# A change to a kernel

A Trainium2 kernel in Tile. Each change is traced through the code before it is run; then its result is given, and at the end why.

## The inputs

From the reference program:

~~~python
D_MODEL = 1024
BATCH = 1
SEQ = 256
DEPTH = 2
HEAD_DIM = 64
DIL_PATTERNS = ((128, 1), (512, 4), (2048, 16))
DIL_HEADS = 4
N_DIL_SUB = DIL_HEADS * len(DIL_PATTERNS)
DIL_QKV = N_DIL_SUB * HEAD_DIM
DIL_OUT = DIL_HEADS * HEAD_DIM
DIL_BLOCK = 64
WIN_HALF = 128
WIN_BLOCK = 128
WIN_Q = D_MODEL
WIN_Q_HEADS = WIN_Q // HEAD_DIM
WIN_KV_HEADS = 4
WIN_KV = WIN_KV_HEADS * HEAD_DIM
N_BRANCH = 2
SPLITS = (DIL_QKV, 2 * DIL_QKV, 3 * DIL_QKV,
          3 * DIL_QKV + WIN_Q, 3 * DIL_QKV + WIN_Q + WIN_KV, 3 * DIL_QKV + WIN_Q + 2 * WIN_KV)
IN_COLS = 3 * DIL_QKV + WIN_Q + 2 * WIN_KV + N_BRANCH * D_MODEL
N_EXPERTS = 16
CAPACITY_FACTOR = 2
D_EXPERT = 1024
RMS_EPS = 1e-6
NEG_INF = -1e30
DEPTH_2 = 1
CTX_LEN = 256
GRID_W = 64
EPS = 1e-6
HG_HEADS = 4
HG_DK = 128
HG_DV = 128
HG_KDIM = HG_HEADS * HG_DK
HG_WIDTH = HG_HEADS * HG_DV
CHUNK = 32
HY_WIDTH = 512
HY_SHORT = 3
HY_EMB = 33
HY_FILTER_HIDDEN = 64
HY_FILTER_SCALE = 0.05
HY_DECAY_TARGET = 1e-2
N_GROUPS = 4
def setup_inputs(seed=0):
    out = dict(first_inputs(seed))
    for name, value in second_inputs(seed + 1).items():
        if name != "x":
            out[name + "_2"] = value
    return out
def setup_inputs(seed=0):
    import zlib
    import numpy as np
    out = dict(_drawn_inputs(seed))
    spreads = {}
    factors = {'norm_mix': 3.988,
     'b_gate': 3.061,
     'sink_logit': 21.448,
     'norm_final': 3.023,
     'ctx_2': 7.644,
     'c_ctx_2': 8.0,
     'ada_b_2': 3.36,
     'norm1_g_2': 4.618,
     'norm2_g_2': 3.179,
     'hgrn_lb_2': 7.467,
     'hgrn_norm_g_2': 8.0,
     'hy_conv_b_2': 8.0,
     'hy_filt_b1_2': 6.34,
     'hy_filt_freq1_2': 8.0,
     'hy_filt_b2_2': 5.881,
     'hy_filt_freq2_2': 8.0,
     'hy_d_2': 2.736,
     'moe_router_g_b_2': 21.634,
     'moe_router_e_b_2': 38.272}
    for name, (base, spread) in spreads.items():
        noise = np.random.default_rng([zlib.crc32(name.encode()), seed]).standard_normal(out[name].shape)
        drawn = base * np.exp(spread * noise) if base else spread * noise
        out[name] = __import__('jax').numpy.asarray(drawn.astype(out[name].dtype))
    for name, factor in factors.items():
        out[name] = (out[name] * factor).astype(out[name].dtype)
    return out
~~~

## The kernel

This version passes the check below. Parts that the changes do not touch are left out, as marked.

~~~python
from contextlib import ExitStack, nullcontext
from itertools import islice
import numpy as np
import concourse.bass as bass
import concourse.tile as tile
from concourse import mybir
F = mybir.dt.float32
FR = mybir.dt.float32r
I32 = mybir.dt.int32
AF = mybir.ActivationFunctionType
OP = mybir.AluOpType
AX = mybir.AxisListType
PSUM = bass.MemoryType.PSUM
T, D = 256, 1024
KD = D // 128
L = 2
NE, CAP = 16, 32
EPS = 1e-6
PW = 2048
BIG = -1e33
HG = 4
NG, EG, CAP2 = 4, 8, 32
NE2 = NG * EG
FE = 512
TWO_PI = (6.28125, 0.00193500518798828125, 3.01991598196e-07)
MAGIC = 12582912.0
class Core:
    def __init__(self, ctx, tc, A):
        self.tc, self.nc, self.A = tc, tc.nc, A
        self.const = ctx.enter_context(tc.tile_pool(name="const", bufs=1))
        self.sb = ctx.enter_context(tc.tile_pool(name="sb", bufs=1))
        self.ps = ctx.enter_context(tc.tile_pool(name="ps", bufs=1, space=PSUM))
        self.flip = self.nsplit = self.nchunk = 0
        self.after = nullcontext
        self.idle, self.pre = (), []
    def load(self, name, shape, dt=F):
        t = self.const.tile(shape, dt, name=name)
        self.nc.sync.dma_start(out=t, in_=self.A[name])
        return t
    def chunk(self, src, parts=1):
        t = self.sb.tile([128, PW], F, name="w", tag="W", bufs=PLACES)
        n = src.shape[1] // parts
        for i in range(parts):
            self.sent = self.nc.sync.dma_start(out=t[:, i * n:(i + 1) * n], in_=src[:, i * n:(i + 1) * n])
        return t
    def next_chunk(self, src, parts=1):
        return self.pre.pop(0) if self.pre else self.chunk(src, parts)
    def fetch(self, out, src):
        with self.tc.issue_after(self.sent.ins):
            self.sent = self.nc.sync.dma_start(out=out, in_=self.A[src] if isinstance(src, str) else src)
    def bank(self, tag):
        return self.ps.tile([128, 512], F, name=tag, tag=tag, bufs=BANKS[tag])
    def t(self, shape, name, bufs=1, tag=None, dt=F):
        tag = tag or name
        if tag in WHOLE:
            tag, bufs = "W", PLACES
        return self.sb.tile(shape, dt, name=name, tag=tag, bufs=bufs)
    def copy(self, out, in_, scale=None, eng=None):
        if eng is None:
            eng = self.flip
            self.flip ^= 1
        if eng:
            if scale is None:
                self.nc.scalar.activation(out, in_, AF.Copy)
            else:
                self.nc.scalar.activation(out, in_, AF.Identity, scale=scale)
        elif scale is None:
            self.nc.vector.tensor_copy(out, in_)
        else:
            self.nc.vector.tensor_scalar(out, in_, scale, None, op0=OP.mult)
    def split(self, src):
        nc, n = self.nc, self.nsplit
        self.nsplit += 1
        hi = self.t([128, 512], "wh", 3, dt=FR)
        lo = self.t([128, 512], "wl", 3, dt=FR)
        self.hi = nc.scalar.activation(hi, src, AF.Copy)
        (nc.gpsimd if n in self.idle or n % 4 == 3 else nc.vector).tensor_tensor(lo, src, hi.bitcast(F), OP.subtract)
        return hi, lo
    def split_to(self, hi, lo, src, scale=None):
        nc = self.nc
        if scale is None:
            nc.scalar.activation(hi, src, AF.Copy)
            nc.vector.tensor_tensor(lo, src, hi.bitcast(F), OP.subtract)
        else:
            nc.scalar.activation(hi, src, AF.Identity, scale=scale)
            nc.vector.scalar_tensor_tensor(lo, src, scale, hi.bitcast(F), op0=OP.mult, op1=OP.subtract)
    def turn(self):
        return self.tc.issue_after(self.hi.ins)
    def mm3(self, out, l, r, start, stop):
        mm = self.nc.tensor.matmul
        mm(out, lhsT=l[0], rhs=r[0], start=start, stop=False)
        mm(out, lhsT=l[0], rhs=r[1], start=False, stop=False)
        mm(out, lhsT=l[1], rhs=r[0], start=False, stop=stop)
    def col_blocks(self, *args):
        for _ in self.col_steps(*args):
            pass
    def col_steps(self, w, nk, x, emit, b0=0):
        p = None
        for g in range(w.shape[1] // 512):
# ... lines 100 to 108 left out
            yield
    def row_blocks(self, *args):
        for _ in self.row_steps(*args):
            pass
    def row_steps(self, ws, x, emit, tag):
        p = [self.bank(tag), self.bank(tag)]
        k, nk = 0, sum(w.shape[1] for w in ws) // 512
# ... lines 116 to 123 left out
        for tt in range(2):
            emit(tt, p[tt])
    def rstd(self, src, n=D, dve=True, tag="P"):
        nc = self.nc
        ss = self.t([128, 2, 2], "ss", 2)
# ... lines 129 to 141 left out
        return r
    def normed(self, src):
        hn = self.t([128, 2, D], "hn")
        rs = self.rstd(src)
        self.nc.vector.tensor_scalar(hn[:, 0, :], src[:, 0, :], rs[:, 0:1], None, op0=OP.mult)
        self.nc.scalar.activation(hn[:, 1, :], src[:, 1, :], AF.Identity, scale=rs[:, 1:2])
        return hn
    def transposed(self, hn, emit, kbs=range(0, KD, 2), banks=("tp",)):
        for kb in kbs:
            p = self.bank(banks[kb // 2 % len(banks)])
            for j in range(2):
                for tt in range(2):
                    self.nc.tensor.transpose(p[:, j * 256 + tt * 128:j * 256 + tt * 128 + 128],
                                             hn[:, tt, (kb + j) * 128:(kb + j + 1) * 128], self.ident)
            for j in range(2):
                emit(kb + j, p[:, j * 256:(j + 1) * 256])
    def pair(self, name):
        return [self.t([128, KD, T], name + i, tag="hT" + i, dt=FR) for i in "ab"]
class Quarters:
    shape = (128, PW)
    def __init__(self, tiles):
        self.tiles = tiles
    def __getitem__(self, at):
        i, o = divmod(at[1].start, 512)
        return self.tiles[i][:, o:o + at[1].stop - at[1].start]
class Ahead:
    def __init__(self, K, h):
        self.K, self.h = K, h
        self.steps = self.run()
    def start(self):
        K = self.K
        self.x = K.pair("hT")
        self.qk = [K.t([128, 8, T], n) for n in ("qa", "qb")]
        self.V = K.t([128, 2, 1024], "V")
        self.Ga, self.Gb = K.t([128, 8, T], "Ga", tag="G"), K.t([128, 8, T], "Gb", tag="hgw")
        self.raw = K.t([128, 8, T], "raw", tag="x")
    def dest(self, j):
        for t, n, o in ((self.qk[0], 4, 0), (self.qk[1], 2, 0), (self.raw, 4, 0), (self.qk[1], 1, 4), (self.Ga, 4, 0), (self.Gb, 4, 0)):
            if j < n:
                return t[:, o + 2 * j:o + 2 * j + 2, :]
            j -= n
    def turned(self, q):
        K, x = self.K, self.x
        K.transposed(self.h, lambda kb, p: K.split_to(x[0][:, kb, :], x[1][:, kb, :], p, K.gmix[:, 1, kb:kb + 1]),
                     (2 * q,))
    def keep(self, q, to, p):
        if q == 0:
            self.K.copy(to, p)
        else:
            self.K.nc.vector.tensor_add(to, p, to)
    def pairs(self, q, c, done=None):
        K, x = self.K, self.x
# ... lines 194 to 207 left out
    def rows(self, q, done=None):
        K, x = self.K, self.x
        w = K.chunk(K.A["wk"][q, 4])
        for c in range(2):
            s = [K.split(w[:, (2 * kk + c) * 512:(2 * kk + c + 1) * 512]) for kk in range(2)]
            for tt in range(2):
                p = K.bank("mm")
                sl = slice(tt * 128, (tt + 1) * 128)
                for kk in range(2):
                    K.mm3(p, (x[0][:, 2 * q + kk, sl], x[1][:, 2 * q + kk, sl]), s[kk], kk == 0, kk == 1)
                to = self.V[:, tt, c * 512:(c + 1) * 512]
                self.keep(q, to, p)
                if done:
                    done(tt, to)
                yield
    def run(self):
        for q in range(3):
            if q == 0:
                self.start()
            self.turned(q)
            for c in range(5):
                yield from self.pairs(q, c)
            yield from self.rows(q)
HEAD = ((1, 3), (0, 3))
WHOLE = {"x", "hTa", "hTb", "qa", "qb", "qc", "V", "G", "hgw", "hn", "ob"}
PLACES = 21
NP = 4
SMALL = {"P": NP, "PT": NP, "wh": 3, "wl": 3, "oa": 2}
BANKS = {"mm": 2, "sc": 2, "tp": 2, "acc": 2}
SLOPE_A = [2.0 ** (-8.0 * (i + 1) / 12) for i in range(12)]
SLOPE_B = [2.0 ** (-8.0 * (i + 1) / 16) for i in range(16)]
def natural(ap):
    return ap.rearrange("p (c b a) -> p a b c", a=4, b=4)
def permuted(ap):
    return ap.rearrange("p (a b c) -> p a b c", a=4, b=4)
def weave(*streams):
    streams = [[g, n, 0.0] for g, n in streams]
    while streams:
        s = min(streams, key=lambda s: s[2])
        if next(s[0], StopIteration) is StopIteration:
            streams.remove(s)
        s[2] += 1.0 / s[1]
def mixer(K, h, l, ada, first=None, ahead=None):
    nc, A = K.nc, K.A
    if ahead:
        x = ahead.x
        ahead.turned(3)
    else:
        w_in = iter(A["w_in"])
        K.idle = range(K.nsplit + HEAD[l][0], K.nsplit + HEAD[l][1])
        x = K.pair("hT")
        K.transposed(h, lambda kb, p: K.split_to(x[0][:, kb, :], x[1][:, kb, :], p, K.gmix[:, l, kb:kb + 1]),
# ... lines 260 to 267 left out
    R = qk[1][:, 6, :]
# ... lines 269 to 273 left out
    else:
        V = K.t([128, 2, 1024], "V")
        Ga, Gb = K.t([128, 8, T], "Ga", tag="G"), K.t([128, 8, T], "Gb", tag="hgw")
    oa = [K.t([128, 2, T], f"oa{i}", 2, tag="oa", dt=FR) for i in range(2)]
    def emit_qd(b, p):
        if b < 6:
            nc.vector.scalar_tensor_tensor(qd[b], p, K.qsc[:, b:b + 1], R, op0=OP.mult, op1=OP.mult)
        else:
            nc.vector.tensor_mul(qd[b], p, R)
# ... lines 283 to 344 left out
    def ttr(P, s, neg, slope, init, m):
        nc.vector.tensor_tensor_reduce(P, s, neg, slope, init, OP.add, OP.max, m)
    def dilated():
        for pair in range(2):
            po = pos[pair]
            for tt in range(2):
                q = slice(tt * 128, tt * 128 + 128)
                PTs = []
                for half in range(2):
# ... lines 354 to 359 left out
                    P = K.t([128, 512], "P", NP)
                    m = K.t([128, 4], "m", 3)
                    ttr(P[:, :256], p[:, :256], K.negd[:, 512 + tt * 256:768 + tt * 256], SLOPE_A[s], -1e30, m[:, 0:1])
                    ttr(P[:, 256:384], p[:, 256:384], K.negd[:, 1024:1152], SLOPE_A[4 + s], m[:, 0:1], m[:, 1:2])
                    ttr(P[:, 384:], p[:, 384:], K.negd[:, 1152:1280], SLOPE_A[8 + s], m[:, 1:2], m[:, 2:3])
                    soften(P.unsqueeze(1), 1, m[:, 2:3])
                    pt = K.bank("tp")
                    for j in range(4):
                        nc.tensor.transpose(pt[:, j * 128:(j + 1) * 128], P[:, j * 128:(j + 1) * 128], K.ident)
                    PT = K.t([128, 512], "PT", NP)
                    K.copy(PT, pt)
                    PTs.append(PT)
                    yield
                for j, (g, kt) in enumerate(((0, 0), (0, 1), (1, tt), (2, tt))):
                    for half in range(2):
                        c = (4 * g + 2 * pair + half) * 64
                        nc.tensor.matmul(po[half * 64:half * 64 + 64, q], lhsT=V[:, kt, c:c + 64],
                                         rhs=PTs[half][:, j * 128:(j + 1) * 128], start=(j == 0), stop=(j == 3))
            K.split_to(oa[0][:, pair, :], oa[1][:, pair, :], po)
    ob = (K.t([128, 8, T], "ob0", tag="hn", dt=FR), K.t([128, 8, T], "ob1", tag="ob", dt=FR))
    def window():
        for pair in range(8):
            po = pos[pair % 2]
            PTs = []
            for half in range(2):
                kv = pair // 4 * 2 + half
                hd = 4 * kv + pair % 4
                hq = slice(half * 64, half * 64 + 64)
                p = K.bank("sc")
                P = K.t([128, 512], "P", NP)
                m = K.t([128, 4], "m", 3)
                sk = K.sink[:, l, hd:hd + 1].to_broadcast([128, 2])
                for tt in range(2):
                    sl = slice(tt * 256, (tt + 1) * 256)
                    q = QS[half][:, pair, tt * 128:(tt + 1) * 128]
                    nc.tensor.matmul(p[:, sl], lhsT=q, rhs=KK[:, half, kv // 2, :], start=True, stop=False)
                    nc.tensor.matmul(p[:, sl], lhsT=q[hq], rhs=KL[hq, kv // 2, :], start=False, stop=True)
                    ttr(P[:, sl], p[:, sl], K.negd[:, sl], SLOPE_B[hd], sk[:, tt:tt + 1], m[:, tt:tt + 1])
                soften(P.rearrange("p (t k) -> p t k", t=2), 2, m[:, :2], sk)
                pt = K.bank("tp")
                for kt in range(2):
                    for tt in range(2):
                        nc.tensor.transpose(pt[:, kt * 256 + tt * 128:kt * 256 + tt * 128 + 128],
                                            P[:, tt * 256 + kt * 128:tt * 256 + kt * 128 + 128], K.ident)
                PT = K.t([128, 512], "PT", NP)
                K.copy(PT, pt)
                PTs.append(PT)
                yield
            for kt in range(2):
                for half in range(2):
                    c = 768 + (pair // 4 * 2 + half) * 64
                    nc.tensor.matmul(po[half * 64:half * 64 + 64, :T], lhsT=V[:, kt, c:c + 64],
                                     rhs=PTs[half][:, kt * 256:(kt + 1) * 256], start=(kt == 0), stop=(kt == 1))
            K.split_to(ob[0][:, pair, :], ob[1][:, pair, :], po)
    def project_w():
        if ahead:
            yield from late[1]
            yield from islice(late2, 3)
            return
        for c in range(5):
            K.col_blocks(K.chunk(next(w_in)), KD, x, emit_qw, 2 * c)
            yield
    def gates():
        if ahead:
            yield from late2
            yield from ahead.pairs(3, 3, done)
            yield from ahead.pairs(3, 4, done)
            return
        for c in range(8):
            def emit(b, p):
                nc.vector.tensor_mul((Ga if b < 8 else Gb)[:, b % 8, :], p, R)
            K.col_blocks(K.chunk(next(w_in)), KD, x, emit, 2 * c)
            yield
    QS = [K.t([128, 8, T], "q0", tag="qc", dt=FR), K.t([128, 8, T], "q1", tag="x", dt=FR)]
    kx = K.t([128, 8, T], "kx", tag="x", dt=FR)
    KK, KL = kx[:, 0:4, :].rearrange("p (x j) t -> p x j t", x=2), kx[:, 4:6, :]
    pos = K.bank("acc").rearrange("p (i t) -> p i t", i=2)
    pos = [pos[:, i] for i in range(2)]
    late2 = ahead and ahead.pairs(3, 2, done)
    weave((project_w(), 5), (dilated(), 8))
    weave((gates(), 8), (islice(ada, 5), 5), (window(), 20))
    def opened(G, b, p, i):
        with K.tc.issue_after(last[-1].ins), K.turn():
            nc.scalar.activation(G[:, b, :], G[:, b, :], AF.Sigmoid, bias=K.bgate[:, l, i + b:i + b + 1])
        nc.vector.tensor_mul(G[:, b, :], p, G[:, b, :])
    K.col_blocks(K.chunk(A["w_a"][l]), 2, oa, lambda b, p: opened(Ga, b, p, 0))
    mT = K.pair("mT")
    def merge(b, p):
        opened(Gb, b, p, 8)
        nc.gpsimd.tensor_add(Ga[:, b, :], Ga[:, b, :], Gb[:, b, :])
        K.split_to(mT[0][:, b, :], mT[1][:, b, :], Ga[:, b, :])
    for c in range(4):
        K.col_blocks(K.chunk(A["w_b"][l, c]), KD, ob, merge, 2 * c)
    for c in range(2):
        def add(tt, p):
            hs = h[:, tt, c * 512:(c + 1) * 512]
            nc.vector.tensor_add(hs, p, hs)
        K.row_blocks([K.chunk(A["w_o"][l, 2 * c + i]) for i in range(2)], mT, add, ("sc", "mm")[c])
        yield
def ada(K, rd):
    nc = K.nc
    p = K.bank("acc")
    for k in range(KD):
        w = K.chunk(K.A["ada"][rd, k])
        with K.after():
            for j in range(4):
                nc.tensor.matmul(p[32 * j:32 * j + 32, :], lhsT=K.cs32[:, k, :],
                                 rhs=w[:, j * 512:(j + 1) * 512], start=(k == 0), stop=(k == KD - 1),
                                 tile_position=(0, 32 * j))
        yield
    ms = K.t([128, 512], "ms", NP, tag="PT")
    nc.vector.tensor_copy(ms, p)
    q = K.bank("tp")
    for b in range(4):
        nc.tensor.transpose(q[:, b * 128:(b + 1) * 128], ms[:, b * 128:(b + 1) * 128], K.ident)
    qv = q.rearrange("p (b j r) -> p j b r", b=4, j=4)
    for j in range(4):
        o = 16 * rd + 4 * j
        nc.vector.tensor_tensor(K.mod[:, o:o + 4, :], qv[:, j, :, 0:2],
                                K.adab[:, o:o + 4].unsqueeze(2).to_broadcast([128, 4, 2]), OP.add)
    if rd == 0:
        nc.vector.tensor_scalar(K.A1, K.mod[:, 8:16, :], 1.0, None, op0=OP.add)
        nc.vector.tensor_tensor(K.A1, K.A1, K.g12[:, 0, :].unsqueeze(2).to_broadcast([128, KD, 2]), OP.mult)
    else:
        nc.vector.scalar_tensor_tensor(K.A2, K.mod[:, 24:32, 0], 1.0, K.g12[:, 1, :], op0=OP.add, op1=OP.mult)
    yield
def ada_gate(K, g):
    nc = K.nc
    p = K.bank("acc")
    for c in range(4):
        w = K.chunk(K.A["ada"][2, 4 * g + c])
        with K.after():
            for j in range(4):
                nc.tensor.matmul(p[32 * j:32 * j + 32, :], lhsT=K.cs32[:, 2 * c + j // 2, :],
                                 rhs=w[:, j * 512:(j + 1) * 512], start=(c == 0), stop=(c == 3),
                                 tile_position=(0, 32 * j))
    gb = K.t([128, 512], "gb", NP, tag="P")
    K.fetch(gb, K.A["gtb"][g])
    K.ms = K.t([128, 512], "ms", tag="wr")
    nc.vector.tensor_add(K.ms, p, gb)
def spread_gate(K, g):
    nc = K.nc
    if g == 0:
        K.gt = K.t([128, PW], "gt", tag="x").rearrange("p (a b) -> p a b", a=2)
    for c in range(2):
        q = K.bank("tp")
        sel = K.t([128, 128], "sel", 2, tag="Ge")
        nc.vector.memset(sel, 0.0)
        for i in (c, 2 + c):
            nc.vector.memset(sel[32 * i:32 * i + 1, :], 1.0)
        nc.tensor.matmul(q, lhsT=sel, rhs=K.ms, start=True, stop=True)
        K.copy(K.gt[:, g, c * 512:(c + 1) * 512], q)
def first_loads(K):
    nc, A = K.nc, K.A
    K.negd = K.t([128, 1280], "negd", tag="cA")
    nc.sync.dma_start(out=K.negd, in_=A["negd"])
    K.sink, K.bgate = K.load("sink", [128, L, 16]), K.load("bgate", [128, L, 16])
    K.gffn = K.load("gffn", [128, L, KD])
    K.wr = K.t([128, L, KD, 32], "wr")
    nc.sync.dma_start(out=K.wr, in_=A["wr"])
    K.iota, K.fold = K.load("iota", [128, CAP2 + 1]), K.load("fold", [128, 96])
    ada_setup(K)
    K.hgn, K.cw, K.hyd = K.load("hgn", [128, 1]), K.load("cw", [128, 4, 12]), K.load("hyd", [128, 4])
    K.br2 = K.load("br2", [128, 36])
def ada_setup(K):
    nc = K.nc
    cv = K.load("cv", [128, KD, 2])
    K.adab = K.load("adab", [128, 32])
    K.g12 = K.load("g12", [128, 2, KD])
    cs = K.const.tile([128, KD, 2], F, name="cs")
    nc.scalar.activation(cs, cv, AF.Silu)
    K.cs32 = K.t([128, KD, 32], "cs32")
    nc.vector.tensor_copy(K.cs32.rearrange("p k (r v) -> p k r v", v=2), cs.unsqueeze(2).to_broadcast([128, KD, 16, 2]))
    K.mod = K.const.tile([128, 32, 2], F, name="mod")
    K.A1 = K.const.tile([128, KD, 2], F, name="A1")
    K.A2 = K.const.tile([128, KD], F, name="A2")
    K.B1, K.B2 = K.mod[:, 0:8, :], K.mod[:, 16:24, 0]
def route(K, h, wr, ne, gain):
    nc = K.nc
    hT = K.t([128, KD, T], "hTr", tag="hn")
    w = 128 // ne
    n = KD // w
# ... lines 542 to 553 left out
        K.routed = nc.tensor.matmul(q[:, tt * ne:(tt + 1) * ne], lhsT=lT[:, tt * 128:(tt + 1) * 128],
                         rhs=K.fold[:, :ne] if ne == 32 else K.fold[:, 32:], start=True, stop=True)
    K.logits = q
    yield
def scaled_tokens(K, h, rs, t, behind):
    for c in range(2):
        sl = slice(c * 512, (c + 1) * 512)
        for tt in range(2):
            with K.tc.issue_after(behind.ins):
                K.nc.scalar.activation(t[:, tt, sl], h[:, tt, sl], AF.Identity, scale=rs[:, tt:tt + 1])
    return t
def experts(K, h, l, mix, ada, prep, ahead=None):
    nc, A = K.nc, K.A
# ... lines 567 to 587 left out
        sent = nc.tensor.transpose(p[:NE, tt * 128:(tt + 1) * 128], aff[:, tt, :], K.ident)
    K.after = lambda: K.tc.issue_after(sent.ins)
    tk = [K.t([128, 512], "tk", 2, tag="oa") for _ in range(2)]
    affN, wk, wk2, pre = (t[:NE, i * T:(i + 1) * T] for t in tk for i in range(2))
# ... lines 592 to 603 left out
    hn = scaled_tokens(K, h, rs, K.t([128, 2, D], "ht2", tag="hTb"), ex)
# ... lines 605 to 621 left out
    nc.vector.tensor_copy(st.rearrange("p a b -> p (a b)"), p[:, :2 * NE])
    K.after = nullcontext
    ohs, xTs = [], []
    def gather(g):
        oh = K.t([128, 2, 8, CAP], "oh", 2, tag="oa")
        for tt in range(2):
            nc.vector.tensor_tensor(oh[:, tt], st[:, tt, 8 * g:8 * g + 8].unsqueeze(2).to_broadcast([128, 8, CAP]),
                                    K.iota[:, 1:CAP + 1].unsqueeze(1).to_broadcast([128, 8, CAP]), OP.is_equal)
        xT = K.t([128, KD, T], "xT", tag="qa" if g else "hTa")
        ohs.append(oh)
        xTs.append(xT)
        return gather_x(K, xT, hn, oh, K.gffn[:, l])
    ga = gather(0)
    own = ("hn", "ob") if ahead else ("G", "V")
    ws = [K.chunk(A["w_eg"][l, i // KD, i % KD]) for i in range(PLACES - 2)]
    hid, Ge = [], []
    gw = K.t([128, 4], "gw4")
    for e in range(NE):
        if e == 2:
            for _ in gather(1):
                pass
        oh, xT = ohs[e // 8], xTs[e // 8]
        gu = K.bank("mm")
        for k in range(KD):
            if e >= 4 and k % 3 == 2:
                next(prep, None)
            next(ga, None)
            w = ws.pop(0) if ws else K.chunk(A["w_eg"][l, e, k])
            for j in range(4):
                nc.tensor.matmul(gu[32 * j:32 * j + 32, :], lhsT=xT[:, k, (e % 8) * CAP:(e % 8 + 1) * CAP],
# ... lines 652 to 656 left out
        if e % 8 == 0:
            hid.append(K.t([128, 8, 4, 64], "hid", tag=own[e // 8]))
        gs = K.t([128, 512], "gs", NP, tag="P")
        K.copy(gs, gu)
# ... lines 661 to 667 left out
        if e % 8 == 7:
            p, q = K.bank("tp"), K.bank("acc")
            for y in range(2):
# ... lines 671 to 677 left out
                for x in range(4):
                    nc.vector.tensor_copy(gw[32 * x:32 * x + 32, e // 8 * 2 + y:e // 8 * 2 + y + 1],
                                          q[32 * x:32 * x + 32, 4 * y + x:4 * y + x + 1])
            Ge.append(K.t([128, 2, T], "Ge4", 2, tag="oa", dt=FR))
            K.copy(Ge[-1].rearrange("p a b -> p (a b)"), p)
    def add(q, y, yd):
        p = K.bank("sc")
        for tt in range(2):
            for i in range(2):
                nc.tensor.matmul(p[:, tt * T:(tt + 1) * T], lhsT=Ge[y // 2][:, y % 2, tt * 128:(tt + 1) * 128],
                                 rhs=yd[:, i], start=(i == 0), stop=(i == 1))
        hs = h[:, :, q * T:(q + 1) * T]
        nc.vector.tensor_add(hs, p.rearrange("p (t c) -> p t c", t=2), hs)
    late = None
    for q in range(4):
        for y in range(NE // 4):
            ws = [K.chunk(A["w_ed"][l, q, 4 * y + x]) for x in range(4)]
            dn = K.bank("acc")
            for fb in range(8):
                for x in range(4):
                    e = 4 * y + x
                    hh, f = divmod(fb, 4)
                    nc.tensor.matmul(dn[32 * x:32 * x + 32, :T], lhsT=hid[e // 8][:, e % 8, f, hh * 32:hh * 32 + 32],
                                     rhs=ws[x][:, fb * T:(fb + 1) * T], start=(fb == 0), stop=(fb == 7),
                                     tile_position=(0, 32 * x))
            if late:
                add(*late)
            yd = K.t([128, 2, T], "yd", NP, tag="PT", dt=FR)
            K.split_to(yd[:, 0], yd[:, 1], dn[:, :T], gw[:, y:y + 1])
            late = (q, y, yd)
            if ahead and q:
                for _ in islice(ahead.steps, (6, 6, 6, 5)[y]):
                    pass
                add(*late)
                late = None
            elif not ahead:
                next(prep, None)
    if late:
        add(*late)
def gather_x(K, xT, hn, oh, gain, bias=None):
    nc = K.nc
    for kb in range(KD):
        p = K.bank("sc")
        for tt in range(2):
            nc.tensor.matmul(p[:, :T], lhsT=hn[:, tt, kb * 128:(kb + 1) * 128],
                             rhs=oh[:, tt].rearrange("p a b -> p (a b)"), start=(tt == 0), stop=(tt == 1))
        if bias is None:
            K.copy(xT[:, kb, :], p[:, :T], gain[:, kb:kb + 1])
        else:
            nc.scalar.activation(xT[:, kb, :], p[:, :T], AF.Identity, bias=bias[:, kb:kb + 1], scale=gain[:, kb:kb + 1])
        yield
def prep(K):
    yield from long_filter(K)
    yield from context(K)
def context(K):
    nc, A = K.nc, K.A
    lbp = K.load("lbp", [128, 2, 8])
    lb = K.const.tile([128, 8], F, name="lb")
    oml = K.const.tile([128, 8], F, name="oml")
    mx = K.const.tile([128, 8], F, name="lbm")
    ex = K.const.tile([128, 2, 8], F, name="lbe")
# ... lines 739 to 745 left out
    K.lb, K.oml = lb, oml
# ... lines 747 to 756 left out
    K.S0 = s0[:, :1024].rearrange("p (d h v) -> p d h v", d=2, h=HG)
    K.row = s0[:, 1024:]
    vc = K.t([128, 2, 512], "vc", tag="hTb")
    ws = [K.chunk(A["w2v"][c]) for c in range(2)]
# ... lines 761 to 803 left out
    nc, A = K.nc, K.A
# ... lines 805 to 809 left out
    def sine(p, nb):
        a = K.t([128, 512], "P", NP)
        n = K.t([128, 512], "PT", NP)
        a, n, n2 = a[:64, :T], n[:64, :T], n[:64, T:]
        nc.vector.tensor_scalar(a, p, fr[:, nb:nb + 1], fr[:, nb + 1:nb + 2], op0=OP.add, op1=OP.mult)
        nc.vector.tensor_scalar(n, a, 0.15915494309189535, MAGIC, op0=OP.mult, op1=OP.add)
        nc.vector.tensor_scalar(n2, n, MAGIC, None, op0=OP.subtract)
        for c in TWO_PI:
            nc.vector.scalar_tensor_tensor(a, n2, -c, a, op0=OP.mult, op1=OP.add)
        nc.vector.tensor_scalar(a, a, 3.1415925, -3.1415925, op0=OP.min, op1=OP.max)
        nc.scalar.activation(a, a, AF.Sin)
        return a
# ... lines 822 to 830 left out
    dec, hs = K.t([128, 4, 512], "dec", tag="hgw"), K.t([128, 4, 512], "hs", tag="x")
# ... lines 832 to 844 left out
    K.KS = K.t([128, 2, 2, 512], "KS", tag="ob")
# ... lines 846 to 853 left out
def token_mixer(K, h):
    nc, A, tc = K.nc, K.A, K.tc
    sc = K.t([128, 2, D], "sincos", tag="V")
    K.fetch(sc, "sincos")
    gf = K.t([128, D], "gf", tag="qc")
# ... lines 859 to 865 left out
    hn = K.normed(h)
    x = K.pair("hT")
    def emit_h(kb, p):
        t = K.t([128, T], "ht", NP, tag="PT")
        nc.scalar.activation(natural(t), permuted(p), AF.Identity, bias=K.B1[:, kb, 0:1], scale=K.A1[:, kb, 0:1])
        nc.vector.tensor_copy(x[0][:, kb, :], t)
        nc.vector.tensor_tensor(x[1][:, kb, :], t, x[0][:, kb, :].bitcast(F), OP.subtract)
    K.transposed(hn, emit_h)
    cb = K.t([128, 5, 256], "cb", tag="cA")
    K.small = cb[:, 4]
    K.tri, K.rmask, K.bmask = cb[:, 0], cb[:, 1:3], cb[:, 3].bitcast(I32).rearrange("p (d t) -> p d t", d=2)
# ... lines 877 to 887 left out
    def emit_z(b, p):
        d, hd = divmod(b, 4)
        nc.scalar.activation(k_[d][:, hd, :], p, AF.Sigmoid, scale=-1.0)
        last.append(nc.scalar.activation(b_[d][:, hd, :], p, AF.Sigmoid))
    def project(*parts):
        for name, n, emit in parts:
            for c in range(n):
                yield from K.col_steps(K.chunk(A[name][c]), KD, x, emit, 2 * c)
    def project_qv():
        yield from project(("w2q", 2, lambda b, p: nc.vector.tensor_copy(q_[:, b, :], p)))
        yield from K.row_steps([K.chunk(A["w2v"][c]) for c in range(2)], x,
                               lambda tt, p: nc.vector.tensor_copy(v[:, tt, :], p), "sc")
# ... lines 900 to 920 left out
    def emit_hy(b, p):
        u = hy[b // 4][:, b % 4, :]
        nc.scalar.activation(u, p, AF.Identity, scale=K.cw[:, 1, b:b + 1], bias=K.cw[:, 3, b:b + 1])
        nc.vector.scalar_tensor_tensor(u[:, 1:], p[:, :T - 1], K.cw[:, 0, b:b + 1], u[:, 1:], op0=OP.mult, op1=OP.add)
        nc.vector.scalar_tensor_tensor(u[:, :T - 1], p[:, 1:], K.cw[:, 2, b:b + 1], u[:, :T - 1],
                                       op0=OP.mult, op1=OP.add)
        if b // 4 == 1:
            nc.gpsimd.tensor_mul(hy[0][:, b % 4, :], hy[0][:, b % 4, :], u)
    def hyena():
# ... lines 930 to 942 left out
        Y = K.t([128, 2, 2, 512], "Y", tag="hn")
        for ft in range(2):
            U = []
# ... lines 946 to 972 left out
        K.yb = y
    oo = [K.bank("acc"), K.bank("acc")]
    def hgrn():
# ... lines 976 to 1028 left out
        S = [K.S0[:, d].rearrange("p a b -> p (a b)") for d in range(2)]
# ... lines 1030 to 1083 left out
    def both():
        yield from hyena()
        yield from hgrn_out()
# ... lines 1087 to 1092 left out
    def opened(G, b, p):
        if b % 2 == 0:
            with tc.issue_after(last[-1].ins), K.turn():
                nc.scalar.activation(G[:, b:b + 2, :], G[:, b:b + 2, :], AF.Sigmoid)
        nc.vector.tensor_mul(G[:, b, :], p, G[:, b, :])
    for c in range(2):
        K.col_blocks(K.chunk(A["w2a"][c]), 4, ya, lambda b, p: opened(Ga, b, p), 4 * c)
    spread_gate(K, 0)
    mT = K.pair("mT")
    def merge(b, p):
        opened(Gb, b, p)
        t = K.t([128, T], "mt", NP, tag="P")
        nc.gpsimd.tensor_tensor(permuted(t), natural(Ga[:, b, :]), natural(Gb[:, b, :]), OP.add)
        K.split_to(mT[0][:, b, :], mT[1][:, b, :], t)
    for c in range(2):
        K.col_blocks(K.chunk(A["w2b"][c]), 4, yb, merge, 4 * c)
    for c in range(2):
        def add(tt, p):
            t1 = K.t([128, 512], "P", NP)
            nc.vector.tensor_mul(t1, p, K.gt[:, 0, c * 512:(c + 1) * 512])
            hs = h[:, tt, c * 512:(c + 1) * 512]
            (nc.vector if tt else nc.gpsimd).tensor_add(hs, hs, t1)
        ws = [K.chunk(A["w2o"][c, i]) for i in range(2)]
        if c == 0:
            K.wr = K.t([128, KD, 64], "wr2", tag="wr")
            K.fetch(K.wr, "wr2")
        K.row_blocks(ws, mT, add, ("sc", "mm")[c])
        yield
def moe(K, h, mix):
    nc, A, tc = K.nc, K.A, K.tc
    next(mix)
    br = K.t([128, 64], "brs")
    p = K.bank("tp")
    for k in range(KD):
        bb = K.t([128, 128], "bb", 2, tag="Ge")
        nc.vector.tensor_copy(bb, K.B2[:, k:k + 1].to_broadcast([128, 128]))
        nc.tensor.matmul(p[:, :64], lhsT=bb, rhs=K.wr[:, k, :], start=(k == 0), stop=(k == KD - 1))
    nc.vector.tensor_add(br[:, :36], p[:, :36], K.br2)
    rt = route(K, h, K.wr, 64, K.A2)
    next(rt)
    next(rt)
    for _ in mix:
        next(rt)
    q = K.logits
    rs = K.rstd(h, dve=False, tag="oa")
    K.after = lambda: tc.issue_after(K.routed.ins)
    ada_gate(K, 1)
    K.after = nullcontext
    R = K.t([128, 3, 2, NE2], "rt", tag="cs32")
    cmb, msk, slot = R[:, 0], R[:, 1], R[:, 2]
# ... lines 1143 to 1148 left out
    pre, eq, el, m8, s1, s2 = s[:, :, 4:8], s[:, :, 8:12], s[:, :, 16:24], s[:, :, 24:32], s[:, :, 32:40], s[:, :, 40:48]
    def over(a, n):
        return a.unsqueeze(2).to_broadcast([128, 2, n])
# ... lines 1152 to 1158 left out
    nc.vector.scalar_tensor_tensor(eq, pre, 1.0, eq, op0=OP.is_equal, op1=OP.mult)
# ... lines 1160 to 1186 left out
    nc.vector.tensor_reduce(pg, pre, axis=AX.X, op=OP.add)
# ... lines 1188 to 1196 left out
    nc.vector.tensor_tensor(s2, s2, over(den, EG), OP.mult)
    nc.vector.tensor_tensor(cmb.rearrange("p t (g e) -> p t g e", g=NG),
                            s2.unsqueeze(2).to_broadcast([128, 2, NG, EG]), eb, OP.mult)
    hs = [K.t([128, 2, D], f"ht{i}", tag=n, dt=FR) for i, n in enumerate(("hTb", "hn"))]
    for tt in range(2):
        for c in range(2):
            sl = slice(c * 512, (c + 1) * 512)
            K.split_to(hs[0][:, tt, sl], hs[1][:, tt, sl], h[:, tt, sl], rs[:, tt:tt + 1])
    mi = K.t([128, 1], "mi", dt=I32)
    most = K.t([128, 1], "most")
    p = K.bank("tp")
    nc.tensor.matmul(p[:, 0:32], lhsT=K.tri[:, 128:], rhs=msk[:, 0], start=True, stop=False)
    nc.tensor.matmul(p[:, 0:32], lhsT=K.tri[:, 128:], rhs=msk[:, 1], start=False, stop=True)
    nc.vector.tensor_reduce(most, p[:, 0:32], axis=AX.X, op=OP.max)
    nc.vector.tensor_copy(mi, most)
    K.pre = [K.chunk(A["w2eg"][2 * i + x, c]) for i in range(2) for c in range(4) for x in range(2)]
    K.pre.append(K.chunk(A["w2ed"][0, 0]))
    K.gf = K.t([128, D], "gf2", tag="cA")
    K.fetch(K.gf, "gfin2")
    moe_round(K, h, hs, cmb, slot, spread_gate)
    n = nc.values_load(mi[0:1, 0:1], min_val=0, max_val=T)
    with tc.If(n > CAP2):
        with tc.For_i(0, T // CAP2 - 1, 1):
            nc.vector.tensor_scalar(slot, slot, -float(CAP2), None, op0=OP.add)
            moe_round(K, h, hs, cmb, slot)
def moe_round(K, h, hn, cmb, slot, gate=None):
    nc, A = K.nc, K.A
    for q in range(NE2 // 8):
        oh = K.t([128, 2, 8, CAP2], "oh", 2, tag="oa", dt=FR)
        for tt in range(2):
            nc.vector.tensor_tensor(oh[:, tt], slot[:, tt, 8 * q:8 * q + 8].unsqueeze(2).to_broadcast([128, 8, CAP2]),
                                    K.iota[:, 1:CAP2 + 1].unsqueeze(1).to_broadcast([128, 8, CAP2]), OP.is_equal)
        xT = K.t([128, KD, T], "xT", tag="hTa")
        for kb in range(KD):
            p = K.bank("sc")
            for n, (part_, tt) in enumerate(((0, 0), (0, 1), (1, 0), (1, 1))):
                nc.tensor.matmul(p[:, :T], lhsT=hn[part_][:, tt, kb * 128:(kb + 1) * 128],
                                 rhs=oh[:, tt].rearrange("p a b -> p (a b)"), start=(n == 0), stop=(n == 3))
            if kb % 2:
                nc.scalar.activation(xT[:, kb, :], p[:, :T], AF.Identity, bias=K.B2[:, kb:kb + 1], scale=K.A2[:, kb:kb + 1])
            else:
                nc.vector.tensor_scalar(xT[:, kb, :], p[:, :T], K.A2[:, kb:kb + 1], K.B2[:, kb:kb + 1],
                                        op0=OP.mult, op1=OP.add)
        for i in (0, 4):
            moe_quad(K, h, xT, oh, cmb, 8 * q + i, i, gate)
            gate = None
def moe_quad(K, h, xT, oh, cmb, e, i, gate):
    nc, A = K.nc, K.A
    hid = []
# ... lines 1246 to 1286 left out
    for hf in range(2):
# ... lines 1288 to 1299 left out
        for tt in range(2):
            p = K.bank("sc")
            for n, part_ in enumerate((hi, lo)):
                nc.tensor.matmul(p, lhsT=Ge[:, tt * 128:(tt + 1) * 128], rhs=part_, start=(n == 0), stop=(n == 1))
            hs = h[:, tt, sl]
            nc.vector.tensor_add(hs, p, hs)
def final(K, h, out):
    nc = K.nc
    y = K.t([128, 2, D], "y", tag="hn")
    rs = K.rstd(h)
    for tt in range(2):
        for c in range(2):
            sl = slice(c * 512, (c + 1) * 512)
            nc.vector.scalar_tensor_tensor(y[:, tt, sl], h[:, tt, sl], rs[:, tt:tt + 1], K.gf[:, sl], op0=OP.mult, op1=OP.mult)
            nc.sync.dma_start(out=out[:, tt, sl], in_=y[:, tt, sl])
def body(tc, A, out, dbg=None):
    with ExitStack() as ctx:
        K = Core(ctx, tc, A)
        nc = K.nc
        dbg = dbg or (lambda *a: None)
        h = K.const.tile([128, 2, D], F, name="h")
        K.gmix, K.ident = K.load("gmix", [128, L, KD]), K.load("ident", [128, 128])
        first = []
        for c in range(2):
            sl = slice(c * 512, (c + 1) * 512)
            nc.scalar.dma_start(out=h[:, :, sl], in_=A["x"][:, :, sl])
            for i in range(2 * c, 2 * c + 2):
                t = K.t([128, 512], "w4", NP, tag="PT")
                nc.sync.dma_start(out=t, in_=A["w_in"][0, :, i * 512:(i + 1) * 512])
                first.append(t)
        K.qsc = K.load("qsc", [128, 14])
        K.mhalf = K.const.tile([128, 2], F, name="mhalf")
        nc.vector.memset(K.mhalf, -0.5)
        K.one = K.const.tile([128, 1], F, name="one")
        nc.vector.memset(K.one, 1.0)
        mod = ada(K, 0)
        ahead = Ahead(K, h)
        experts(K, h, 0, mixer(K, h, 0, mod, Quarters(first)), mod, iter(()), ahead)
        mod, pr = ada(K, 1), prep(K)
        experts(K, h, 1, mixer(K, h, 1, mod, ahead=ahead), mod, pr)
        for _ in pr:
            pass
# ... lines 1342 to 1345 left out
QORDER = [4 * (2 * (b // 4) + half) + b % 4 for b in range(8) for half in range(2)]
PERM = np.array([(p // 64) + 4 * ((p // 16) % 4) + 16 * (p % 16) for p in range(T)])
NATURAL = np.argsort(PERM)
def part(a):
    return np.moveaxis(a.reshape(a.shape[0] // 128, 128, *a.shape[1:]), 1, 0)
def cols(a):
    k, n = a.shape[0] // 128, a.shape[1] // 128
    return a.reshape(k, 128, n, 128).transpose(2, 1, 0, 3).reshape(n, 128, k * 128)
def pieces(a):
    n, _, x = a.shape
    if x <= PW:
        m = PW // x
        return a.reshape(n // m, m, 128, x).transpose(0, 2, 1, 3).reshape(n // m, 128, PW)
    return a.reshape(n, 128, x // PW, PW).transpose(0, 2, 1, 3).reshape(-1, 128, PW)
def rows(a):
    k, n = a.shape[0] // 128, a.shape[1] // 512
    return a.reshape(k // 4, 4, 128, n, 512).transpose(3, 0, 2, 1, 4).reshape(-1, 128, PW)
def constants():
# ... lines 1364 to 1368 left out
    def masked(ok):
        return np.where(ok, -d, f(BIG)).astype(f)
# ... lines 1371 to 1379 left out
    r, col = np.repeat(np.arange(4), 64), np.tile(np.arange(64), 4)
    om = (1.0 / (10000.0 ** (np.arange(256, dtype=f) / f(256)))).astype(f)
    def axis(pos):
        a = (pos[:, None].astype(f) * om[None]).astype(f)
        return np.concatenate([np.sin(a), np.cos(a)], axis=1)
    o["sincos"] = part(np.concatenate([axis(r), axis(col)], axis=1).astype(f)[PERM])
    o["tri"] = np.concatenate([s[:, None] < s[None, :], np.ones((128, 128))], axis=1).astype(f)
    same = s[:, None] // 32 == s[None, :] // 32
# ... lines 1388 to 1430 left out
    wr = i["w_router"].reshape(L, KD, 128, NE).transpose(2, 0, 1, 3)
# ... lines 1432 to 1450 left out
    wr = np.concatenate([i["moe_router_g_w_2"][0], we, np.zeros((D, 28), np.float32)], axis=1)
# ... lines 1452 to 1470 left out
def kernel(**inputs):
# ... lines 1472 to 1477 left out
    A = {k[3:]: nc.dram_tensor(k, a.shape, mybir.dt.from_np(a.dtype), kind="ExternalInput").ap()
         for k, a in arrays.items()}
    out = nc.dram_tensor("out_y", (128, 2, D), F, kind="ExternalOutput").ap()
# ... lines 1481 to 1486 left out
~~~

## The check

Each version is built for the chip and then run in the instruction-level simulator with its race detector on. The run must end, and the outputs must be finite and agree with the reference within bounds. A version can fail by a data race, a semaphore race, a deadlock, NaN or inf, wrong values, a read of memory that it has not written, or a refusal by the build. The simulator fills memory that was never written with NaN and refuses most reads of bytes that still belong to an earlier tile. Tile gives a tile its slot at its first write; tiles of one tag take their slots in the order in which the code first writes them, while other ready work may be reordered; a deadlock over slots is found when the kernel is built. The race detector takes semaphore waits and drains, with what follows from them, as order. Queue order serves between TensorE's matmuls and transposes, except in the row-tile case below; on another engine it does not order a compute instruction's write after an earlier compute instruction's read, whatever the distance. It also counts as data races, when nothing orders them, two engines on one PSUM bank and 32-partition quadrant, reads included; two matmuls from different row tiles of one tiling mode into one bank and quadrant; and two Pool instructions in which different Q7 cores both read or both write the same 16 partitions, the cores being counted from each operand's start partition. A wait on an engine's compute instruction covers its earlier compute instructions. Most reads of SBUF or PSUM bytes last written under another tensor's name are refused, padding included.

## Change 1, to the kernel above

~~~diff
--- before.py
+++ after.py
@@ -1,5 +1,5 @@
 from contextlib import ExitStack, nullcontext
-from itertools import islice
+from itertools import cycle, islice
 import numpy as np
 import concourse.bass as bass
 import concourse.tile as tile
@@ -32,28 +32,32 @@
         self.ps = ctx.enter_context(tc.tile_pool(name="ps", bufs=1, space=PSUM))
         self.flip = self.nsplit = self.nchunk = 0
         self.after = nullcontext
-        self.idle, self.pre = (), []
+        self.idle, self.pre, self.sent = (), [], None
+        self.use("W")
     def load(self, name, shape, dt=F):
         t = self.const.tile(shape, dt, name=name)
-        self.nc.sync.dma_start(out=t, in_=self.A[name])
+        self.fetch(t, name)
         return t
+    def use(self, places):
+        self.ring = cycle(places)
+    def fetch(self, out, src):
+        with self.tc.issue_after(self.sent.ins) if self.sent else nullcontext():
+            self.sent = self.nc.sync.dma_start(out=out, in_=self.A[src] if isinstance(src, str) else src)
     def chunk(self, src, parts=1):
-        t = self.sb.tile([128, PW], F, name="w", tag="W", bufs=PLACES)
+        tag = next(self.ring)
+        t = self.sb.tile([128, PW], F, name="w", tag=tag, bufs=PLACES[tag])
         n = src.shape[1] // parts
         for i in range(parts):
-            self.sent = self.nc.sync.dma_start(out=t[:, i * n:(i + 1) * n], in_=src[:, i * n:(i + 1) * n])
+            self.fetch(t[:, i * n:(i + 1) * n], src[:, i * n:(i + 1) * n])
         return t
     def next_chunk(self, src, parts=1):
         return self.pre.pop(0) if self.pre else self.chunk(src, parts)
-    def fetch(self, out, src):
-        with self.tc.issue_after(self.sent.ins):
-            self.sent = self.nc.sync.dma_start(out=out, in_=self.A[src] if isinstance(src, str) else src)
     def bank(self, tag):
         return self.ps.tile([128, 512], F, name=tag, tag=tag, bufs=BANKS[tag])
     def t(self, shape, name, bufs=1, tag=None, dt=F):
         tag = tag or name
         if tag in WHOLE:
-            tag, bufs = "W", PLACES
+            tag, bufs = "T", PLACES["T"]
         return self.sb.tile(shape, dt, name=name, tag=tag, bufs=bufs)
     def copy(self, out, in_, scale=None, eng=None):
         if eng is None:
@@ -230,7 +234,9 @@
             yield from self.rows(q)
 HEAD = ((1, 3), (0, 3))
 WHOLE = {"x", "hTa", "hTb", "qa", "qb", "qc", "V", "G", "hgw", "hn", "ob"}
-PLACES = 21
+ROOM2 = "TWWTTTTWWTTTWWWW"
+ROOM, FEW = "TWWWWTTTTTTWWTTTWWW", "WWWWTWWWWWT"
+PLACES = {"W": 9, "T": 12}
 NP = 4
 SMALL = {"P": NP, "PT": NP, "wh": 3, "wl": 3, "oa": 2}
 BANKS = {"mm": 2, "sc": 2, "tp": 2, "acc": 2}
@@ -376,7 +382,7 @@
                         nc.tensor.matmul(po[half * 64:half * 64 + 64, q], lhsT=V[:, kt, c:c + 64],
                                          rhs=PTs[half][:, j * 128:(j + 1) * 128], start=(j == 0), stop=(j == 3))
             K.split_to(oa[0][:, pair, :], oa[1][:, pair, :], po)
-    ob = (K.t([128, 8, T], "ob0", tag="hn", dt=FR), K.t([128, 8, T], "ob1", tag="ob", dt=FR))
+    ob = []
     def window():
         for pair in range(8):
             po = pos[pair % 2]
@@ -410,6 +416,8 @@
                     c = 768 + (pair // 4 * 2 + half) * 64
                     nc.tensor.matmul(po[half * 64:half * 64 + 64, :T], lhsT=V[:, kt, c:c + 64],
                                      rhs=PTs[half][:, kt * 256:(kt + 1) * 256], start=(kt == 0), stop=(kt == 1))
+            if not ob:
+                ob.extend(K.t([128, 8, T], f"ob{i}", tag="ob", dt=FR) for i in range(2))
             K.split_to(ob[0][:, pair, :], ob[1][:, pair, :], po)
     def project_w():
         if ahead:
@@ -454,6 +462,7 @@
         def add(tt, p):
             hs = h[:, tt, c * 512:(c + 1) * 512]
             nc.vector.tensor_add(hs, p, hs)
+        K.use("W" if c else "T")
         K.row_blocks([K.chunk(A["w_o"][l, 2 * c + i]) for i in range(2)], mT, add, ("sc", "mm")[c])
         yield
 def ada(K, rd):
@@ -512,11 +521,11 @@
 def first_loads(K):
     nc, A = K.nc, K.A
     K.negd = K.t([128, 1280], "negd", tag="cA")
-    nc.sync.dma_start(out=K.negd, in_=A["negd"])
+    K.fetch(K.negd, "negd")
     K.sink, K.bgate = K.load("sink", [128, L, 16]), K.load("bgate", [128, L, 16])
     K.gffn = K.load("gffn", [128, L, KD])
     K.wr = K.t([128, L, KD, 32], "wr")
-    nc.sync.dma_start(out=K.wr, in_=A["wr"])
+    K.fetch(K.wr, "wr")
     K.iota, K.fold = K.load("iota", [128, CAP2 + 1]), K.load("fold", [128, 96])
     ada_setup(K)
     K.hgn, K.cw, K.hyd = K.load("hgn", [128, 1]), K.load("cw", [128, 4, 12]), K.load("hyd", [128, 4])
@@ -633,7 +642,9 @@
         return gather_x(K, xT, hn, oh, K.gffn[:, l])
     ga = gather(0)
     own = ("hn", "ob") if ahead else ("G", "V")
-    ws = [K.chunk(A["w_eg"][l, i // KD, i % KD]) for i in range(PLACES - 2)]
+    K.use(ROOM)
+    ws = [K.chunk(A["w_eg"][l, i // KD, i % KD]) for i in range(len(ROOM))]
+    K.use("WT" if ahead else FEW)
     hid, Ge = [], []
     gw = K.t([128, 4], "gw4")
     for e in range(NE):
@@ -691,6 +702,8 @@
     late = None
     for q in range(4):
         for y in range(NE // 4):
+            if q == 1 and y == 0:
+                K.use(FEW)
             ws = [K.chunk(A["w_ed"][l, q, 4 * y + x]) for x in range(4)]
             dn = K.bank("acc")
             for fb in range(8):
@@ -714,6 +727,7 @@
                 next(prep, None)
     if late:
         add(*late)
+    K.use("W")
 def gather_x(K, xT, hn, oh, gain, bias=None):
     nc = K.nc
     for kb in range(KD):
@@ -1112,7 +1126,9 @@
             nc.vector.tensor_mul(t1, p, K.gt[:, 0, c * 512:(c + 1) * 512])
             hs = h[:, tt, c * 512:(c + 1) * 512]
             (nc.vector if tt else nc.gpsimd).tensor_add(hs, hs, t1)
+        K.use("W" if c else "T")
         ws = [K.chunk(A["w2o"][c, i]) for i in range(2)]
+        K.use("W")
         if c == 0:
             K.wr = K.t([128, KD, 64], "wr2", tag="wr")
             K.fetch(K.wr, "wr2")
@@ -1209,14 +1225,18 @@
     nc.tensor.matmul(p[:, 0:32], lhsT=K.tri[:, 128:], rhs=msk[:, 1], start=False, stop=True)
     nc.vector.tensor_reduce(most, p[:, 0:32], axis=AX.X, op=OP.max)
     nc.vector.tensor_copy(mi, most)
+    K.use(ROOM2)
     K.pre = [K.chunk(A["w2eg"][2 * i + x, c]) for i in range(2) for c in range(4) for x in range(2)]
-    K.pre.append(K.chunk(A["w2ed"][0, 0]))
-    K.gf = K.t([128, D], "gf2", tag="cA")
-    K.fetch(K.gf, "gfin2")
-    moe_round(K, h, hs, cmb, slot, spread_gate)
+    K.use("WWTWT")
+    def gate(*args):
+        spread_gate(*args)
+        K.gf = K.t([128, D], "gf2", tag="cA")
+        K.fetch(K.gf, "gfin2")
+    moe_round(K, h, hs, cmb, slot, gate)
     n = nc.values_load(mi[0:1, 0:1], min_val=0, max_val=T)
     with tc.If(n > CAP2):
         with tc.For_i(0, T // CAP2 - 1, 1):
+            K.sent = None
             nc.vector.tensor_scalar(slot, slot, -float(CAP2), None, op0=OP.add)
             moe_round(K, h, hs, cmb, slot)
 def moe_round(K, h, hn, cmb, slot, gate=None):
@@ -1325,7 +1345,7 @@
             nc.scalar.dma_start(out=h[:, :, sl], in_=A["x"][:, :, sl])
             for i in range(2 * c, 2 * c + 2):
                 t = K.t([128, 512], "w4", NP, tag="PT")
-                nc.sync.dma_start(out=t, in_=A["w_in"][0, :, i * 512:(i + 1) * 512])
+                K.fetch(t, A["w_in"][0, :, i * 512:(i + 1) * 512])
                 first.append(t)
         K.qsc = K.load("qsc", [128, 14])
         K.mhalf = K.const.tile([128, 2], F, name="mhalf")
~~~

### Trace

1. The hunks, in order.
- Import of `cycle`.
- `Core.__init__`: `sent = None`, `self.use("W")`.
- `load`, `chunk`, `first_loads` and the `w4` loads now go through `fetch`, which puts each `nc.sync` DMA behind the previous one with `issue_after`.
- `chunk` takes its tag from `self.ring`, with `bufs=PLACES[tag]`.
- `t`: WHOLE tags map to "T".
- `PLACES` goes from 21 shared slots to W = 9 and T = 12; strings ROOM, ROOM2, FEW.
- `ob` is created inside `window`, both tiles with tag "ob".
- `mixer`: `w_o` chunks on "T" for c = 0, "W" for c = 1.
- `experts`: prefetch of `len(ROOM)` chunks, then ring "WT" or FEW, FEW at q = 1, "W" at the end.
- `token_mixer`: `w2o` chunks on "T", then "W".
- `moe`: 16 prefetched chunks on ROOM2, the `w2ed[0, 0]` prefetch removed, ring "WWTWT", the `gf2` load moved into `gate`, `K.sent = None` in the loop.

2. Space and operands. 9 + 12 = 21 slots of 128 × 2048 fp32, 8192 bytes a partition each, the same total as before. No PSUM tile, dtype or engine changes, and the loads moved into `fetch` copy fp32 to fp32 on the sync queue.

3. Names. `use("W")` only builds a `cycle`, and the first `fetch` takes `nullcontext()` because `sent` is None. ROOM = "TWWWWTTTTTTWWTTTWWW" has 1+4+6+2+3+3 = 19 letters, equal to the old `PLACES - 2`: 9 W and 10 T. ROOM2 has 1+2+4+2+3+4 = 16 letters, 8 W and 8 T, equal to 2 × 4 × 2 chunks.

4. `ob`. Both old tags, "hn" and "ob", are in WHOLE, so the tag was already shared. The first write is `K.split_to(ob[0][:, pair, :], ...)` at pair 0, directly after `extend`, and slots come at the first write, so nothing moves. `window` is exhausted by `weave` before `col_blocks(..., ob, merge, ...)` reads the list.

5. What the chain adds. All loads through `fetch` now issue in code order. A load that lacks a slot holds back every later load, so its slot must be freed by work that needs no later load. Tiles of one tag were already first written in code order; the new constraint is across W, T and the small tags.

6. Mixer, layer 0, T count. Live in the weaves: x (2), two qk tiles, V, Ga, Gb, QS (2), kx, ob (2): 12 at most, fewer once the qk tiles are consumed. The third use of "qc" and the creation of qk are in left-out lines. Weight chunks are all W and are consumed one by one. At `mT` the pair x is dead, since `gates` has ended. At `w_o`, c = 0, only mT (2), Ga, Gb and ob (2) until `merge` ends and two chunks remain. The printed lines show no excess over 12.

7. Experts prefetch. Can 10 T chunks get slots? `ga = gather(0)` writes only `oh` at once; `gather_x` is a generator, so xT (tag "hTa", now T) is first written at `next(ga, None)` in e = 0, k = 0, after all 19 chunks in code order. Live T before the chunks: hn (`ht2`), which the gather still reads. Count: 1 + 10 = 11, xT is the 12th. The matmul at k = 0 reads xT and chunk 0, a T chunk, and frees it. Chunks 5, 6, 7 free three more in e = 0, which serve `hid[0]` at the end of e = 0 and the second xT at e = 2. W holds exactly 9. mT is dead once the mixer's last `row_blocks` ends. In layer 1 `prep` first advances at `e >= 4` in the printed lines, and the Ahead tiles are dead. The count is tight and closes; most of lines 567 to 621 are left out.

8. Experts steady state, layer 0. Ring "WT" with at most hn, two xT and two hid live: at most 5 of 12, the rest stream. The down loop needs four chunks at once, because `fb` is the outer loop: 2 W and 2 T. At q = 1, y = 0 the ring becomes FEW = W W W W T W W W W W T, and `ahead.start()` adds x (2), qk (2), V, Ga, Gb, raw = 8. With hid (2) that is 10, leaving 2 T slots. In FEW the T letters are 6 and 5 apart, so four consecutive chunks hold at most one T. `ahead` chunks draw from the same ring, and `rows` uses one chunk at a time. In the down loop the four chunks of a group are consumed together, so their slots likely return without a load for a later group.

9. Experts, layer 1. FEW throughout. Among the T tiles are hn, xT (2), hid (2) and prep's dec, hs, KS, vc, s0, not all live together, with hn dead after e = 2 and the xT tiles dead before the down loop. `context` holds two `w2v` chunks at once beside streaming ones, drawn from FEW. Most of `long_filter` and `context` is left out.

10. Small loads in the chain. `first_loads` and the `w4` loads take first slots of their tags, four of NP = 4. `gb` in `ada_gate` was already behind the last chunk. `wr2` on tag "wr" waits for `K.ms` to be read by `spread_gate(K, 0)`, which precedes it in code and needs no later load, so the c = 1 chunks behind it are only delayed.

11. `gf2` on tag "cA", one slot. Its slot is held by `cb` (`K.tri`, `K.small`). Now `gate` runs `spread_gate(*args)` and then the fetch, inside the first `moe_quad`. `K.tri` is last read in the printed lines before the prefetch. `K.gf` is read only in `final`, after its write. Readers of `K.small` and the call of `gate` are in left-out lines.

12. `moe` prefetch. T live: hs (2), `K.gt` (1), 8 chunks, then xT as the 12th, first written after the chunks. With `ada_gate`'s W chunks consumed earlier, 8 W chunks fit in 9. The first quad consumes the first eight letters, T W W T T T T W, freeing five T slots for its own tiles.

13. Removed prefetch. Does dropping `w2ed[0, 0]` from `K.pre` misalign the pops? `next_chunk` returns `self.pre.pop(0) if self.pre else self.chunk(src, parts)`. With the old list of 16 `w2eg` chunks and then one `w2ed`, the 17th call must have asked for `w2ed[0, 0]`. It now finds the list empty and loads its own `src`. The calling lines in `moe_quad` are left out; the fallback covers the case by construction.

14. The loop. `K.sent = None` at the top of `For_i` removes an edge from the body to an instruction outside it. The only printed sync DMAs after the loop are the stores in `final`, which bypass `fetch`. All removed `dma_start` lines return inside `fetch`, so no data wait is lost.

15. Weighing. No race, unwritten read or illegal operand appears. The one open danger is a slot deadlock at build, from a T count above 12 in left-out lines. The riskiest new access is the first write of xT after the ROOM prefetch, closed by the count hn + 10 chunks + xT = 12 and by chunk 0 being freed in `ws.pop(0)` at k = 0. The version is expected to pass, with deadlock the next most likely outcome.

Verdict before the run: it passes the check (chance of passing: 66 in 100).

### Result

The version passed the check. It also gave the right result on a Trainium2 chip.

## Why change 1 passed

A near version deadlocked:

~~~text
DeadlockException: Deadlock detected!
Tile sc_13572 (needed by I-13573, InstMatmult from kernel.py::1254) is waiting for a slot of tag 'sc' (without tag= or offset=, a tile's tag is its name) of pool 'ps' (bufs=2); all of that tag's slots are held by sc_13560, sc_13566.
Tile xT_13559 (needed by I-13565, InstTensorScalarPtr from kernel.py::1259) is waiting for a slot of tag 'T' of pool 'sb' (bufs=12); all of that tag's slots are held by gt_12964, ht0_13505, ht1_13506, w_13522, w_13528, w_13530, w_13532, w_13534, w_13540, w_13542, w_13544, w_13554.
[cut]
~~~

From that version to this one:

~~~diff
--- before.py
+++ after.py
@@ -235,5 +235,5 @@
 HEAD = ((1, 3), (0, 3))
 WHOLE = {"x", "hTa", "hTb", "qa", "qb", "qc", "V", "G", "hgw", "hn", "ob"}
-ROOM2 = "TWWTTTTWWTTTWWWWT"
+ROOM2 = "TWWTTTTWWTTTWWWW"
 ROOM, FEW = "TWWWWTTTTTTWWTTTWWW", "WWWWTWWWWWT"
 PLACES = {"W": 9, "T": 12}
@@ -1228,5 +1228,4 @@
     K.use(ROOM2)
     K.pre = [K.chunk(A["w2eg"][2 * i + x, c]) for i in range(2) for c in range(4) for x in range(2)]
-    K.pre.append(K.chunk(A["w2ed"][0, 0]))
     K.use("WWTWT")
     def gate(*args):
~~~

The weakest place is the slot budget of tag "T" at the `moe` prefetch. The rule comes from the code and from how Tile gives slots: tiles of one tag are first written in code order, `PLACES = {"W": 9, "T": 12}`, and `xT = K.t([128, KD, T], "xT", tag="hTa")` in `moe_round` is first written after every chunk of `K.pre`. So `xT` gets its slot only after the prefetched T chunks have theirs.

With `ROOM2 = "TWWTTTTWWTTTWWWW"` there are 1 + 4 + 3 = 8 T chunks. The two `hs` tiles and `gt` are counted beside them: 2 + 1 + 8 = 11, and `xT` is the twelfth.

The near version had a 17th letter T and `K.pre.append(K.chunk(A["w2ed"][0, 0]))`, a ninth T chunk. Its message lists gt_12964, ht0_13505, ht1_13506 and nine `w` tiles as the 12 holders, with xT_13559 waiting. The chunks' readers likely need `xT` first, so no slot returns. The wait of sc_13572 follows: sc_13560 and sc_13566 are likely the gather banks whose evacuation writes `xT`. The message shows slot waits, which Tile finds at build, so that version gave no program for a chip.

The trace in hindsight. Step 12 decided it: "hs (2), `K.gt` (1), 8 chunks, then xT as the 12th" matches the holders in the near version's message, less one chunk. The last sentence of step 12 is wrong: `K.pre` holds `w2eg[2 * i + x, c]` for indices 0 to 3 with four chunks each, and the old list went on with `w2ed[0, 0]`, so the first quad takes all 16 chunks, not the first eight, as step 13 itself implies. The count of 12 is not affected.

Step 13 treated the removed `w2ed[0, 0]` prefetch as a question of pop alignment and did not tie it to the slot count. Step 15 named the ROOM prefetch in `experts` as riskiest; `moe` is equally at 12 and is where the near version broke.

Steps 6, 7, 9, 11 and 13 rested on left-out lines, and step 12 on `moe_quad`'s for the order of consumption. The pass settles that no slot deadlock arises there.

To carry over. When a shared slot tag is split into smaller tags, count for each tag the live tiles plus the prefetched chunks at every prefetch, and check that a slot remains for the tile, written later in code order, that the chunks' readers need.
